# A change to a kernel

A Trainium2 kernel in raw Bass. Each change is traced through the code before it is run; then its result is given, and at the end why.

## The inputs

From the reference program:

~~~python
D_MODEL = 1024
BATCH = 1
SEQ = 256
DEPTH = 1
LRU_WIDTH = 1024
LRU_HEADS = 16
LRU_HEAD_DIM = LRU_WIDTH // LRU_HEADS
LRU_CONV = 4
LRU_C = 8.0
HYENA_WIDTH = 1024
HYENA_ORDER = 2
HYENA_CONV = 3
FILTER_EMB = 33
FILTER_BANDS = (FILTER_EMB - 1) // 2
FILTER_HIDDEN = 64
DECAY_FAST = 0.3
DECAY_SLOW = 1.5
DECAY_TARGET = 1e-2
N_BRANCHES = 2
IN_COLS = 2 * LRU_WIDTH + (HYENA_ORDER + 1) * HYENA_WIDTH + N_BRANCHES * D_MODEL
N_EXPERTS = 16
CAPACITY_FACTOR = 2
D_FF_EXPERT = 2 * D_MODEL
EPS = 1e-6
DEPTH_2 = 2
CHUNK = 64
N_MEM = 256
HEAD_DIM = 64
A_HEADS = 6
A_WIDTH = A_HEADS * HEAD_DIM
A_DECAY_LORA = 32
A_ICLR_LORA = 32
A_VRES_LORA = 32
A_GATE_LORA = 64
A_GN_EPS = 64e-5
A_PROJ = 3 * A_WIDTH + A_DECAY_LORA + A_ICLR_LORA + A_GATE_LORA
B_HEADS = 6
B_WIDTH = B_HEADS * HEAD_DIM
B_PREV_CHUNKS = 8
B_BAND = (B_PREV_CHUNKS + 1) * CHUNK
REL_MAX = 256
N_REL = CHUNK - 1 + REL_MAX + 1
C_GROUPS = 4
C_GROUP_DIM = 64
C_WIDTH = C_GROUPS * C_GROUP_DIM
X_HEADS = 4
def setup_inputs(seed=0):
    out = dict(first_inputs(seed))
    for name, value in second_inputs(seed + 1).items():
        if name != "x":
            out[name + "_2"] = value
    return out
def setup_inputs(seed=0):
    import zlib
    import numpy as np
    out = dict(_drawn_inputs(seed))
    spreads = {}
    factors = {'g_mix': 3.905,
     'lru_b_r': 8.0,
     'lru_b_i': 8.0,
     'conv_b_b': 8.0,
     'filt_b1': 5.806,
     'filt_b2': 2.816,
     'filt_freq': 8.0,
     'g_ffn': 3.399,
     'g_final': 4.459,
     'a_k_k_2': 8.0,
     'a_gn_b_2': 6.207,
     'b_q_gain_2': 5.756,
     'b_k_gain_2': 5.164,
     'norm_cross_2': 4.269,
     'norm_mem_2': 2.908,
     'x_q_gain_2': 4.378,
     'x_k_gain_2': 4.433}
    for name, (base, spread) in spreads.items():
        noise = np.random.default_rng([zlib.crc32(name.encode()), seed]).standard_normal(out[name].shape)
        drawn = base * np.exp(spread * noise) if base else spread * noise
        out[name] = __import__('jax').numpy.asarray(drawn.astype(out[name].dtype))
    for name, factor in factors.items():
        out[name] = (out[name] * factor).astype(out[name].dtype)
    return out
~~~

## The kernel

This version passes the check below. Parts that the changes do not touch are left out, as marked.

~~~python
import math
from contextlib import ExitStack
import numpy as np
import concourse.bass as bass
from concourse import mybir
F32 = mybir.dt.float32
F32R = mybir.dt.float32r
ALU = mybir.AluOpType
ACT = mybir.ActivationFunctionType
AXX = mybir.AxisListType.X
P = 128
T = 256
TT = T // P
D = 1024
KD = D // P
SLOT = 2048
RING = 4
ERING = 16
ESLOTS = 24
PAIR = 2 * ESLOTS
EXPERTS, CAP, FE = 16, 32, 2048
EPS = 1e-6
LAYERS = 2
# ... lines 24 to 26 left out
HP = AW // P
# ... lines 28 to 34 left out
    cols, at = {}, 0
# ... lines 36 to 50 left out
    cols, at = {}, 0
# ... lines 52 to 93 left out
    tt = np.linspace(0.0, 1.0, T, dtype=f4)[:, None]
# ... lines 95 to 97 left out
    lo, hi = math.log(1e-2) / 1.5, math.log(1e-2) / 0.3
    deltas = np.abs(np.linspace(lo, hi, D, dtype=f4))[None, :]
    return {"consts": c, "dft": dft.astype(f4), "zT": np.ascontiguousarray(z.T.astype(f4)), "deltas": deltas.astype(f4)}
def stream_plan():
    plan = []
    for part, first, count in (("a_x", 0, 4), ("hy_v", 8, 4), ("hy_x1", 12, 4), ("hy_x2", 16, 4),
                               ("a_gate", 4, 4), ("gates", 20, 8)):
        plan += [(part, i, "w_in", first + i) for i in range(count)]
    for part in ("w_a_out", "w_b_out", "w_o"):
        plan += [(part, i, part, i) for i in range(4)]
    moe = len(plan)
    after = []
    def ffn(l, which):
        for f in range(FSTEPS + 1):
# ... lines 112 to 114 left out
            if f:
                after.append(((which, l, "down", f - 1), f - 1, f"{which}_wo", (l, f - 1)))
    for l in range(LAYERS):
# ... lines 118 to 125 stand in the diff
    return plan, moe, after
class Banks:
    def __init__(self, plan, banks, sems):
        self.banks, self.sems, self.reader, self.count, self.at = banks, sems, [], [], {}
        seen = {"act": 0, "dve": 0, None: 0}
        for g, (key, reader) in enumerate(plan):
# ... lines 132 to 138 left out
    def was_read(self, eng, key):
        g = self.at[key]
        eng.wait_ge(self.sems[self.reader[g]], self.count[g])
    def claim(self, pe, key):
        g = self.at[key]
        assert g == self.next, (key, g, self.next)
        self.next += 1
        if g >= 4 and self.reader[g - 4]:
            pe.wait_ge(self.sems[self.reader[g - 4]], self.count[g - 4])
        return self.banks[g % 4]
def dense_plan():
    plan = []
    for part, count, reader in (("a_x", 4, "dve"), ("hy_v", 4, "dve"), ("hy_x1", 4, "dve"), ("hy_x2", 4, "dve"),
                                ("a_gate", 4, "act"), ("gates", 8, "act"),
                                ("w_a_out", 4, "dve"), ("w_b_out", 4, "dve"), ("w_o", 4, "dve")):
        plan += [((part, i), reader) for i in range(count)]
    plan += [(("moe", i), None) for i in range(4)]
    def ffn(l, which):
        for f in range(FSTEPS):
            plan.append(((which, l, "gate", f), "dve"))
# ... lines 159 to 166 stand in the diff
def small_plan():
    plan = []
    def add(reader, *key):
        plan.append((key, reader))
    add("act", "norm", "g_mix")
    for part in ("v", "x1"):
# ... lines 173 to 175 left out
        for kind in range(2):
# ... lines 177 to 180 left out
    for n in range(2):
        for tt in range(TT):
# ... lines 183 to 191 left out
                    add("dve", "spec_u", n, half, f, im)
# ... lines 193 to 198 stand in the diff
            add("act", "h_tok", tt, i)
# ... lines 200 to 202 left out
    for l in range(LAYERS):
# ... lines 204 to 221 left out
        for kind in range(3):
# ... lines 223 to 228 left out
        for tt in range(TT):
# ... lines 230 to 244 left out
                add("dve", "y", l, tt, p)
# ... lines 246 to 255 stand in the diff
                add("dve", "xscore", l, h, it)
# ... lines 257 to 264 left out
def program(nc, A, out):
    ctx = ExitStack()
    with ctx:
        def sb(name, shape, dt=F32):
            return ctx.enter_context(nc.sbuf_tensor(name, shape, dt))
# ... lines 270 to 274 left out
        def S(name):
            if name not in sems:
                sems[name] = ctx.enter_context(nc.semaphore(name))
            return sems[name]
        PCOL, npc = param_columns()
        CCOL, ncc = constant_columns()
        par = sb("par", [P, npc])
# ... lines 282 to 284 left out
        sq = sb("sq", [P, KD, T])
        rstd = sb("rstd", [P, T])
        tiny = sb("tiny", [P, 64])
        v_first = sb("v_first", [P, HP, T])
# ... lines 289 to 291 left out
        hx, h_hi, h_lo = shared("hx", 2 * KD * T, [("h_hi", [P, KD, T]), ("h_lo", [P, KD, T])])
        h = sq
        SCR = 96 * 256
        scr, halves = shared("scr", SCR, [("halves", [P, 2 * KD * T])])
        ctx.enter_context(nc.sbuf_tensor("scr_rest", [P, SCR - 2 * KD * T], F32))
        psd = [ctx.enter_context(nc.psum_tensor(f"psd{i}", [P, 512], F32)) for i in range(4)]
        psx = [ctx.enter_context(nc.psum_tensor(f"psx{i}", [P, 512], F32)) for i in range(4)]
        def at(kib, *shape, parts=P):
            n = math.prod(shape)
            v = scr[0:parts, int(kib * 256):int(kib * 256) + n]
            assert kib * 256 + n <= SCR
            names = " ".join("abcd"[:len(shape)])
            return v if len(shape) == 1 else v.rearrange(
                f"p ({names}) -> p {names}", **{k: s for k, s in zip("abcd", shape)})
        def pc(name, i=0, lo=0, hi=P):
            return par[lo:hi, PCOL[name] + i:PCOL[name] + i + 1]
        def cst(name, n):
            return con[:, CCOL[name]:CCOL[name] + n]
        ident, ones, bones = cst("ident", P), cst("ones", P), cst("bones", P)
        eps_col = con[:, CCOL["eps"]:CCOL["eps"] + 1]
        gneps_col = con[:, CCOL["gneps"]:CCOL["gneps"] + 1]
        plan, MOE, after = stream_plan()
# ... lines 314 to 326 left out
        slots_done = S("slots_done")
        x_done = S("small_done")
        d_read = {"act": S("dense_read_act"), "dve": S("dense_read_dve")}
        x_read = {"act": S("small_read_act"), "dve": S("small_read_dve")}
        DB = Banks(dense_plan(), psd, d_read)
        XB = Banks(small_plan(), psx, x_read)
        def slot_of(key):
            return SN[key if key in SN else (key, key[3])]
        def d_ready(eng, key):
            eng.wait_ge(slots_done, slot_of(key) + 1)
            return DB.bank(key)
        def x_ready(eng, *key):
            eng.wait_ge(x_done, XB.at[key] + 1)
            return XB.bank(key)
# ... lines 341 to 353 left out
        def cut_ahead(cutter, key):
            n = slot_of(key)
            last = max(s for s in dense_slots if (s < MOE) == (n < MOE))
            cutter.upto(min(dense_slots[min(dense_at[n] + 2, len(dense_slots) - 1)], last))
        def prime(cutter, key):
            cutter.upto(dense_slots[dense_at[slot_of(key)] + 1])
        def m2(bank):
            return bank[:, :].rearrange("p (m t) -> p m t", m=2)
        def tri(bank, n=P):
# ... lines 363 to 369 stand in the diff
                eng.wait_ge(h_ready, 4 * NORMS.index(part) + i + 1)
            elif part in ("moe_acc", "ffn1", "ffn2"):
# ... lines 372 to 389 left out
        aff, lg, slots = at(15, TT, 16), at(15.25, TT, 16), at(15.5, TT, 16)
# ... lines 391 to 397 stand in the diff
        al, rt, be, kt = at(39, HP, T), at(42, HP, T), at(45, HP, T), at(48, HP, T)
# ... lines 399 to 401 left out
        MATS = {n: [at(63 + 1.5 * (2 * i + p), HP, P) for p in range(2)] for i, n in enumerate(
# ... lines 403 to 412 left out
        probT = at(81, 6, 3, P)
# ... lines 414 to 427 stand in the diff
        @block.tensor
        def _(pe):
            act_halves = (h_hi, h_lo)
            def done(ins):
                ins.then_inc(x_done, 1)
            def cut(n, **kw):
                j = dense_at[n]
                pe.wait_ge(lo_cut, 2 * j + 1)
                name = list(kw)[0]
                return [w[j % 2][:, :].rearrange(f"p ({name} c) -> p {name} c", **kw) for w in (w_hi, w_lo)]
            def rest_cut(n):
                pe.wait_ge(lo_cut, 2 * dense_at[n] + 2)
            def three(o, w, a, start, stop, **kw):
                for i, (u, v) in enumerate(((0, 0), (0, 1), (1, 0))):
                    mm = pe.matmul(o, w[u], a[v], start=start and i == 0, stop=stop and i == 2, **kw)
                return mm
# ... lines 444 to 465 left out
            def dense(key, rhs=act_halves, g=None, ready=None, tiles=2):
                b = m2(DB.claim(pe, key))
                w = cut(slot_of(key), k=KD)
                for m in range(tiles):
                    for k in range(KD):
                        if g is not None and m == 0 and k % 2 == 0:
                            pe.wait_ge(h_ready, 4 * NORMS.index(g) + k // 2 + 1)
                        if ready and m == 0 and k % 2 == 0:
                            pe.wait_ge(S(ready[0]), ready[1] + k // 2 + 1)
                        if m == 0 and k == KD // 2:
                            rest_cut(slot_of(key))
                        c = slice(m * P, (m + 1) * P)
                        mm = three(b[:, m, :], [v[:, k, c] for v in w], [v[:, k, :] for v in rhs],
                                   k == 0, k == KD - 1)
                mm.then_inc(slots_done, 1)
# ... lines 481 to 567 left out
            for n in range(2):
# ... lines 569 to 597 left out
                for i in range(4):
# ... lines 599 to 609 left out
                    done(mm)
            pe.wait_ge(S("z_cut"), 1)
# ... lines 612 to 617 stand in the diff
                for k in range(KD):
                    if tt == 0 and k % 2 == 0:
                        pe.wait_ge(h_ready, 4 * NORMS.index("g_ffn") + k // 2 + 1)
# ... lines 621 to 632 left out
            for tt in range(TT):
                mm = pe.transpose(psd[2][0:16, tt * P:(tt + 1) * P], aff[:, tt, :], ident)
# ... lines 635 to 642 stand in the diff
            mm.then_inc(S("slots_turned"), 1)
            XB.was_read(pe, ("h_tok", 1, 1))
            turn = psd[0][:, :].rearrange("p (b n) -> p b n", b=4)
            def landed(pair, s):
# ... lines 647 to 653 stand in the diff
                    for tt in range(TT):
                        mm = pe.matmul(psd[0][:, k * CAP:(k + 1) * CAP], h_tok[:, tt, k * P:(k + 1) * P],
# ... lines 656 to 671 left out
                for tt in range(TT):
                    mm = pe.transpose(psd[1][:, tt * P:(tt + 1) * P],
                                      weighted[:, tt, :, :].rearrange("p j c -> p (j c)"), ident)
                mm.then_inc(S("PT_made"), 1)
                pe.wait_ge(S("actT"), 2 * pair + e + 1)
                for t in range(0, 8, 2):
                    for q in (t, t + 1):
                        landed(pair, first + 16 + q)
                    for half in range(2):
                        for j in range(4):
                            n, kt_ = first + 16 + t + j // 2, 2 * t + j
                            mm = pe.matmul(psd[2 + half][32 * j:32 * j + 32, :],
                                           actT[:, kt_ % 4, 32 * (kt_ // 4):32 * (kt_ // 4) + 32],
                                           down_rows(n)[:, j % 2, half * 512:(half + 1) * 512], start=(t == 0), stop=(t == 6),
# ... lines 686 to 699 stand in the diff
# ... lines 700 to 891 left out
                for name, src, flag in (("mean", yy, "y_ready"), ("var", sq[:, 0:3, :], "yc_sq"),
                                        ("bonus", e1, "rk_ready")):
                    pe.wait_ge(S(flag), l + 1)
                    for i in range(2):
                        b = m2(XB.claim(pe, (name, l, i)))
# ... lines 897 to 943 stand in the diff
# ... lines 944 to 955 left out
                for hd in range(4):
                    b = m2(XB.claim(pe, ("xatt", l, hd)))
                    XB.was_read(pe, ("xprob_tr", l, hd))
                    for c in range(2):
                        for mt in range(2):
                            mm = pe.matmul(b[:, c, :], xv[:, mt, (2 * hd + c) * P:(2 * hd + c + 1) * P],
# ... lines 962 to 968 stand in the diff
            def read(ins):
                ins.then_inc(x_read["act"], 1)
            def copy(o, i):
                return act.activation(o, i, ACT.Copy)
# ... lines 973 to 988 left out
            def cut_acts(src, hi, pieces_=range(4), mid=None):
                for i in pieces_:
                    two = slice(2 * i, 2 * i + 2)
                    cut_act(src[:, two, :], hi[:, two, :])
                if mid:
                    mid()
            def norm(g, part=None, l=None, src=None, hi=h_hi, each=None, between=None, before_cut=None, mid=None):
# ... lines 996 to 1010 left out
                if before_cut:
# ... lines 1012 to 1024 stand in the diff
                    x_made(act, part, l, i)
# ... lines 1026 to 1035 stand in the diff
            def ffn(which, l):
# ... lines 1037 to 1114 left out
            for i in range(4):
# ... lines 1116 to 1121 stand in the diff
            act.drain().then_inc(S("aff_exp"), 1)
            for tt in range(TT):
# ... lines 1124 to 1131 stand in the diff
                    act.wait_ge(S("turned"), 2 * pair + e + 1)
# ... lines 1133 to 1138 stand in the diff
                cutter.upto(slot_of(first))
                late_norm(f"norm_ffn1{l}", "ffn2" if l else "g_final", l - 1 if l else None, first, True)
                ffn("ffn1", l)
                first = (("mix_in", l), 0)
                cutter.upto(slot_of(first))
                late_norm(f"norm_mix{l}", "ffn1", l, first, True)
# ... lines 1145 to 1226 left out
                act.activation(sq[:, 0:3, :], yy, ACT.Square).then_inc(S("yc_sq"), 1)
                cut_acts(ycat, h_hi, (2, 3))
                for i in range(2):
# ... lines 1230 to 1260 stand in the diff
                    act.wait_ge(S("xscore_max"), 4 * l + hd + 1)
# ... lines 1262 to 1265 left out
                    act.drain().then_inc(S("xscore_exp"), 1)
# ... lines 1267 to 1274 stand in the diff
        def _(dve):
            def read(ins):
                ins.then_inc(x_read["dve"], 1)
            def dread(ins):
                ins.then_inc(d_read["dve"], 1)
            def tt_(o, a, b, op):
                return dve.tensor_tensor(o, a, b, op)
# ... lines 1282 to 1294 left out
            def low(src, hi, lo, i, flag):
                two = slice(2 * i, 2 * i + 2)
                cut_act(src[:, two, :], hi[:, two, :], lo[:, two, :]).then_inc(S(flag), 1)
            def cut_acts(src, flag=None, pieces_=range(4)):
                dve.drain().then_inc(S("act_made"), len(pieces_))
                for i in pieces_:
                    two = slice(2 * i, 2 * i + 2)
                    cut_act(src[:, two, :], h_hi[:, two, :], h_lo[:, two, :])
                if flag:
                    dve.drain().then_inc(S(flag), 1)
            def norm(g, dst=None, src=None, halves_=(h_hi, h_lo), before_cut=None, mid=None):
# ... lines 1306 to 1312 left out
                for i in range(5):
                    if i < 4:
                        for k in (2 * i, 2 * i + 1):
                            ins = dve.scalar_tensor_tensor(out=dst[:, k, :], in0=src[:, k, :], scalar=pc(g, k),
                                                           in1=rstd[:, :], op0=ALU.mult, op1=ALU.mult)
                        ins.then_inc(S("act_made") if halves_ else h_ready, 1)
                    if i and halves_:
                        two = slice(2 * i - 2, 2 * i)
# ... lines 1321 to 1341 stand in the diff
                dve.drain()
# ... lines 1343 to 1357 left out
                def evict(i):
                    b = m2(x_ready(dve, which, l, i))
                    read(dve.scalar_tensor_tensor(out=x[:, 2 * i:2 * i + 2, :], in0=b, scalar=0.5,
                                                  in1=x[:, 2 * i:2 * i + 2, :], op0=ALU.mult, op1=ALU.add))
# ... lines 1362 to 1579 left out
            for tt in range(TT):
# ... lines 1581 to 1587 stand in the diff
                for tt in range(TT):
                    tt_(weighted[:, tt, :, :],
                        onehot[:, tt, bass.ds(2 * pair + e, 1), :].broadcast_to([P, 4, CAP]),
                        aff[:, tt, bass.ds(2 * pair + e, 1)].unsqueeze(2).broadcast_to([P, 4, CAP]), ALU.mult)
                dve.drain()
                dve.wait_ge(slots_done, PAIR * pair + first + 16)
                dve.wait_ge(S("sg_e"), 2 * pair + e + 1)
                tt_(act_e, psd[1][:, :], sg_e, ALU.mult).then_inc(S("act_e"), 1)
                dve.wait_ge(S("PT_made"), 2 * pair + e + 1)
# ... lines 1597 to 1605 stand in the diff
            norm("g_final", x, halves_=None)
            for l in range(LAYERS):
                if l == 0:
                    first = ("ffn1", l, "gate", 0)
# ... lines 1610 to 1777 left out
                for i in range(2):
                    b, m = m2(x_ready(dve, "bonus", l, i)), 2 - i
                    two = slice(2 * i, 2 * i + m)
# ... lines 1781 to 1785 left out
# ... lines 1786 to 1812 stand in the diff
# ... lines 1813 to 1830 left out
                for hd in range(4):
                    b = x_ready(dve, "xatt", l, hd)
# ... lines 1833 to 1846 stand in the diff
                    ffn("ffn2", l)
        @block.gpsimd
        def _(pool):
            def load(dst, src, flag):
                pool.dma_start(dst, src).then_inc(S(flag), 16)
# ... lines 1852 to 1871 left out
            load(w3h[:, :, :, :], w3[0], "w3_in0")
# ... lines 1873 to 1879 stand in the diff
                load(rbias[:, :, :], A["rel_bias"][l].rearrange("p (h n) -> p h n", h=6), f"att_in{l}")
# ... lines 1881 to 1915 left out
                else:
# ... lines 1917 to 1923 stand in the diff
        def _(sp):
            def slot(n, src, words=SLOT):
                if n >= RING:
                    sp.wait_ge(lo_cut, 2 * (n - RING + 1))
                sp.dma_start(ring[n % RING][:, 0:words], src).then_inc(land[n % RING], 16)
# ... lines 1929 to 1943 left out
            for s in range(ERING):
                if s == ERING_SCR:
                    sp.wait_ge(S("z_cut"), 1)
                elif s == ERING_SCR + 5:
                    sp.wait_ge(S("merged"), 4)
                elif ERING_RING <= s < ERING_RING + RING:
                    sp.wait_ge(lo_cut, 2 * (MOE - RING + s - ERING_RING + 1))
                elif s == ERING_CUT:
                    sp.wait_ge(slots_done, MOE - 1)
# ... lines 1953 to 1965 stand in the diff
                    sp.wait_ge(slots_done, FREE + ERING_RING + m + 1)
                else:
                    sp.wait_ge(lo_cut, 2 * (dense_at[n - RING] + 1))
                src, words = A[name][l, i], SLOT
# ... lines 1970 to 1992 left out
    PCOL, npc = param_columns()
# ... lines 1994 to 2007 left out
        for kind, name in enumerate(("lru_w_r", "lru_w_i")):
# ... lines 2009 to 2027 left out
        "mix_out": np.stack([tiles(w) for w in a["w_out_2"]]),
        "x_wkv": np.stack([tiles(w) for w in a["x_wkv_2"]]),
# ... lines 2030 to 2040 left out
    A, arrays = {}, {}
    for name, v in feed.items():
        arrays[f"in_{name}"] = np.ascontiguousarray(v)
        A[name] = nc.dram_tensor(f"in_{name}", v.shape, F32, kind="ExternalInput").ap()
# ... lines 2045 to 2048 left out
~~~

## The check

Each version is built for the chip and then run in the instruction-level simulator with its race detector on. The run must end, and the outputs must be finite and agree with the reference within bounds. A version can fail by a data race, a semaphore race, a deadlock, NaN or inf, wrong values, a read of memory that it has not written, or a refusal by the build. The simulator fills memory that was never written with NaN and refuses most reads of bytes that still belong to an earlier tile.

## Change 1, to the kernel above

~~~diff
--- before.py
+++ after.py
@@ -118,8 +118,6 @@
         ffn(l, "ffn1")
         after += [(("mix_in", l), i, "mix_in", (l, i)) for i in range(11)]
         after += [(("mix_out", l), i, "mix_out", (l, i)) for i in range(4)]
-        after += [(("x_k", l), i, "x_wkv", (l, i)) for i in range(4)]
-        after += [(("x_v", l), i, "x_wkv", (l, 4 + i)) for i in range(4)]
         after += [(("x_q", l), i, "x_wq", (l, i)) for i in range(4)]
         after += [(("x_o", l), i, "x_wo", (l, i)) for i in range(4)]
         ffn(l, "ffn2")
@@ -159,8 +157,8 @@
             plan.append(((which, l, "up", f), "dve"))
     for l in range(LAYERS):
         ffn(l, "ffn1")
-        for part, count, reader in (("mix_in", 11, "dve"), ("mix_out", 4, "dve"), ("x_k", 4, "act"),
-                                    ("x_v", 4, "act"), ("x_q", 4, "act"), ("x_o", 4, "dve")):
+        for part, count, reader in (("mix_in", 11, "dve"), ("mix_out", 4, "dve"), ("x_q", 4, "dve"),
+                                    ("x_o", 4, "dve")):
             plan += [(((part, l), i), reader) for i in range(count)]
         ffn(l, "ffn2")
     return plan
@@ -193,6 +191,7 @@
         for i in range(4):
             add("dve", "inv", n, i)
     add("act", "norm", "g_ffn")
+    add("act", "norm_mem")
     add("dve", "router")
     for tt in range(TT):
         for i in range(2):
@@ -246,10 +245,7 @@
         for x, r in (("mean", "dve"), ("var", "act"), ("bonus", "dve")):
             for i in range(2):
                 add(r, x, l, i)
-        add("act", "norm", f"norm_mem{l}")
         add("act", "norm", f"norm_cross{l}")
-        for i in range(2):
-            add("act", "xnorm", l, "k", i)
         add("act", "xnorm", l, "q", 0)
         for h in range(4):
             for it in range(2):
@@ -363,7 +359,7 @@
             return bank[:, 0:HP * n].rearrange("p (q n) -> p q n", q=HP)
         NORMS = ["g_mix", "g_ffn", "g_final"]
         for l in range(LAYERS):
-            NORMS += [f"norm_ffn1{l}", f"norm_mix{l}", f"norm_mem{l}", f"norm_cross{l}", f"norm_ffn2{l}"]
+            NORMS += [f"norm_ffn1{l}", f"norm_mix{l}", f"norm_cross{l}", f"norm_ffn2{l}"]
         sq_ready, h_ready = S("sq_ready"), S("h_ready")
         def x_made(eng, part, l, i):
             if part == "g_final":
@@ -391,7 +387,11 @@
         sg_e, act_e, actT, ye = at(16, 512), at(18, 512), at(20, 4, P), at(22, 2, 512)
         wk, msk, slotT, ones16 = (at(26 + i, T, parts=16) for i in range(4))
         top8 = at(30, 8, parts=16)
-        wr = at(46, KD, EXPERTS)
+        wr = v_first[:, 0, 0:KD * EXPERTS].rearrange("p (k e) -> p k e", k=KD)
+        mem, mem_sq, rmem = at(40, KD, T), at(22, 2, 2, T), at(31, T)
+        mem_n, kv_w = (x, sq), at(32, SLOT)
+        kv_st, k_sq, k_rs, k_gain = at(26, 512), at(28, 2, T), at(30, T), at(15.75, LAYERS, 2)
+        kv = nc.dram_tensor("kv", (LAYERS, 8, P, 512), F32, kind="Internal").ap()
         sg, fa = at(0, 2, 2, T), at(4, 2, 2, T)
         fa_hi, fa_lo = (halves[:, i * 1024:(i + 1) * 1024].rearrange("p (f i t) -> p f i t", f=2, i=2) for i in (2, 3))
         ycat, pb, ts = at(0, 8, T), at(8, NPB, T), at(29, 10, T)
@@ -414,14 +414,13 @@
         up, wa, wb = at(45, 2, 16 + T), at(48, 2, 16 + T), at(51, 2, 16 + T)
         poolw = at(90, 2, P)
         mn_hi, mn_lo = (halves[:, i * 2048:(i + 1) * 2048].rearrange("p (k t) -> p k t", k=KD) for i in (0, 1))
-        xk, xv, xq = at(16, 8, T), at(24, TT, D), at(32, 8, T)
+        xk, xv, xq = at(64, 8, T), at(80, TT, D), at(32, 8, T)
         xprob, xpT, xo = at(40, 8, T), at(48, 4, 2, T), at(56, 8, T)
         vdn, vup, vtmp = at(92.5, HP, 32), at(93, AW, parts=32), at(94.5, T, parts=32)
-        memT, sqk, sqq = at(64, 8, T), at(56, 8, T), at(72, 8, T)
-        rs4 = memT[:, 0:4, :]
+        sqq = at(72, 8, T)
         late_sq = at(16, 8, T)
-        squares_of = {g: late_sq for g in NORMS if g.startswith(("norm_ffn", "norm_mix"))}
-        SUMMED = [g for g in NORMS if g in squares_of or g.startswith("norm_cross")]
+        squares_of = {g: late_sq for g in NORMS if g.startswith(("norm_ffn", "norm_mix", "norm_cross"))}
+        SUMMED = [g for g in NORMS if g in squares_of]
         squares_summed = S("squares_summed")
         by_token = rstd[:, :].unsqueeze(1).broadcast_to([P, 2, T])
         block = ctx.enter_context(nc.Block())
@@ -612,6 +611,11 @@
             for i in range(4):
                 dense(("w_b_out", i))
             then_norm("w_o", "g_ffn", ("merged", 0), (mn_hi, mn_lo))
+            b = XB.claim(pe, ("norm_mem",))
+            pe.wait_ge(S("mem_squared"), 1)
+            for i in range(2):
+                mm = pe.matmul(b[:, 0:T], ones, mem_sq[:, 0, i, :], start=(i == 0), stop=(i == 1))
+            done(mm)
             b = XB.claim(pe, ("router",))
             pe.wait_ge(S("wr_in"), 16)
             for tt in range(TT):
@@ -635,8 +639,9 @@
             mm.then_inc(S("aff_turned"), 1)
             acc = [m2(XB.claim(pe, ("moe_acc", i))) for i in range(4)]
             for k in range(KD):
-                pe.matmul(acc[k // 2][:, k % 2, :], ident, x[:, k, :], start=(k % 2 == 0), stop=False,
-                          skip_group_check=True)
+                mm = pe.matmul(acc[k // 2][:, k % 2, :], ident, x[:, k, :], start=(k % 2 == 0), stop=False,
+                               skip_group_check=True)
+            mm.then_inc(S("x_moved"), 1)
             pe.wait_ge(S("slotT"), 1)
             for tt in range(TT):
                 mm = pe.transpose(psd[3][:, tt * 16:tt * 16 + 16], slotT[:, tt * P:(tt + 1) * P], ident[0:16, 0:16])
@@ -647,7 +652,7 @@
                 pe.wait_ge(e_land[s % ERING], pair * (16 * PAIR // ERING) + 16 * (s // ERING + 1))
             def down_rows(s):
                 return e_ring[s % ERING].rearrange("p (i c) -> p i c", i=2)
-            def expert(pair, e):
+            def expert(pair, e, keys):
                 first = e * ESLOTS
                 pe.wait_ge(S("onehot"), 1)
                 for k in range(KD):
@@ -686,14 +691,32 @@
                                            skip_group_check=True)
                             if half == 1 and j >= 2:
                                 mm.then_inc(slots_done, 1)
+                pe.wait_ge(S("mem_normed"), 1)
+                pe.wait_ge(S("kv_w_landed"), 32 * pair + 16 * e + 16)
+                w = kv_w.rearrange("p (k c) -> p k c", k=KD)
+                for m in range(2):
+                    tile = slice(m * P, (m + 1) * P)
+                    for k in range(KD):
+                        a, b = (w[:, k, tile], mem_n[e][:, k, :]) if keys else (mem_n[e][:, k, tile], w[:, k, :])
+                        mm = pe.matmul(m2(psd[0])[:, m, :], a, b, start=(k == 0), stop=(k == KD - 1))
+                mm.then_inc(S("kv_made"), 1)
                 pe.wait_ge(S("PT_ready"), 2 * pair + e + 1)
                 pe.wait_ge(S("ye_ready"), 4 * pair + 2 * e + 2)
                 for k in range(KD):
+                    if keys and k == KD // 2:
+                        pe.wait_ge(S("k_squared"), 2 * pair + e + 1)
+                        for m in range(2):
+                            mm = pe.matmul(psd[1][:, 0:T], ones, k_sq[:, m, :], start=(m == 0), stop=(m == 1))
+                        mm.then_inc(S("k_summed"), 1)
                     pe.matmul(acc[k // 2][:, k % 2, :], ye[:, k // 4, (k % 4) * P:(k % 4 + 1) * P], PT,
                               start=False, stop=False, skip_group_check=True)
-            with pe.Fori(0, EXPERTS // 2) as pair:
-                for e in range(2):
-                    expert(pair, e)
+                pe.wait_ge(S("kv_read"), 2 * pair + e + 1)
+                if keys:
+                    pe.wait_ge(S("k_root"), 2 * pair + e + 1)
+            for keys in (True, False):
+                with pe.Fori(0 if keys else 4, 4 if keys else 8) as pair:
+                    for e in range(2):
+                        expert(pair, e, keys)
             pe.drain().then_inc(x_done, 4)
             norm("g_final")
             for l in range(LAYERS):
@@ -897,47 +920,23 @@
                         for m in range(2 if i == 0 else 1):
                             mm = pe.matmul(b[:, m, :], bones, src[:, 2 * i + m, :], start=True, stop=True)
                         done(mm)
-                norm(f"norm_mem{l}")
                 pe.wait_ge(S("mix_cat"), l + 1)
                 for i in range(4):
                     dense((("mix_out", l), i))
                 for i in range(4):
-                    dense((("x_k", l), i), (mn_hi, mn_lo), f"norm_mem{l}" if i == 0 else None)
-                    if i == 1:
+                    dense((("x_q", l), i), (mn_hi, mn_lo), g=f"norm_cross{l}" if i == 0 else None)
+                    if i == 0:
                         norm(f"norm_cross{l}")
-                for i in range(4):
-                    if i == 1:
-                        for n in range(2):
-                            b = m2(XB.claim(pe, ("xnorm", l, "k", n)))
-                            pe.wait_ge(S("x_sq"), 8 * l + 2 * n + 2)
-                            for m in range(2):
-                                for c in range(2):
-                                    mm = pe.matmul(b[:, m, :], ones, sqk[:, 4 * n + 2 * m + c, :],
-                                                   start=(c == 0), stop=(c == 1))
-                            done(mm)
-                    key = (("x_v", l), i)
-                    b = m2(DB.claim(pe, key))
-                    w = cut(slot_of(key), k=KD)
-                    for tt in range(TT):
-                        for k in range(KD):
-                            if tt == 0 and k == KD // 2:
-                                rest_cut(slot_of(key))
-                            mm = three(b[:, tt, :], [v[:, k, tt * P:(tt + 1) * P] for v in (mn_hi, mn_lo)],
-                                       [v[:, k, :] for v in w], k == 0, k == KD - 1)
-                    mm.then_inc(slots_done, 1)
-                for i in range(4):
-                    dense((("x_q", l), i), g=f"norm_cross{l}" if i == 0 else None)
                 b = XB.claim(pe, ("xnorm", l, "q", 0))
                 for hd in range(4):
-                    pe.wait_ge(S("x_sq"), 8 * l + 4 + hd + 1)
+                    pe.wait_ge(S("x_sq"), 4 * l + hd + 1)
                     for it in range(TT):
                         j = 2 * hd + it
                         for c in range(2):
                             mm = pe.matmul(b[:, j:j + 1], sqq[:, 2 * hd + c, it * P:(it + 1) * P], ones[:, 0:1],
                                            start=(c == 0), stop=(c == 1))
                 done(mm)
-                pe.wait_ge(S("xk_ready"), l + 1)
-                DB.was_read(pe, (("x_q", l), 3))
+                pe.wait_ge(S(f"kv_in{l}"), 80)
                 for hd in range(4):
                     for it in range(TT):
                         b = XB.claim(pe, ("xscore", l, hd, it))
@@ -962,7 +961,7 @@
                                            xpT[:, hd, mt, :], start=(mt == 0), stop=(mt == 1))
                     done(mm)
                 for i in range(4):
-                    dense((("x_o", l), i), ready=None if i else ("xo_cut", 4 * l))
+                    dense((("x_o", l), i), (mn_hi, mn_lo), ready=None if i else ("xo_cut", 4 * l))
                 ffn("ffn2", l)
         @block.scalar
         def _(act):
@@ -1012,13 +1011,7 @@
                     before_cut()
                 if hi is not None:
                     cut_acts(h, hi, mid=mid)
-            def scaled_hi(g, i):
-                pieces[0] += 1
-                ffn_pieces[0] += 1
-                for k in (2 * i, 2 * i + 1):
-                    ins = act.activation(h_hi[:, k, :], x[:, k, :], ACT.Copy, scale=pc(g, k))
-                ins.then_inc(S("act_hi_cut"), 1)
-            def late_norm(g, part, l, first, early, each=None):
+            def late_norm(g, part, l, first, early, each=None, hi=h_hi):
                 for i in range(4):
                     if each:
                         each(i)
@@ -1026,10 +1019,9 @@
                     two = slice(2 * i, 2 * i + 2)
                     act.activation(late_sq[:, two, :], x[:, two, :], ACT.Square).then_inc(sq_ready, 1)
                     if early:
-                        scaled_hi(g, i)
+                        cut_acts(h, hi, (i,))
                 if not early:
-                    for i in range(4):
-                        scaled_hi(g, i)
+                    cut_acts(h, hi)
                 prime(cutter, first)
                 b = x_ready(act, "norm", g)
                 read(act.activation(rstd[:, :], b[:, 0:T], ACT.Sqrt, bias=eps_col, scale=1.0 / D))
@@ -1116,6 +1108,8 @@
                 cut_ahead(cutter, ("w_b_out", i))
                 cut_acts(gated, mn_hi, (i,))
             norm("g_ffn", "w_o", hi=None, each=lambda i: cut_ahead(cutter, ("w_o", i)))
+            b = x_ready(act, "norm_mem")
+            read(act.activation(rmem, b[:, 0:T], ACT.Sqrt, bias=eps_col, scale=1.0 / D))
             act.wait_ge(S("lg_shift"), 1)
             for tt in range(TT):
                 act.activation(aff[:, tt, :], lg[:, tt, :], ACT.Exp, accum_out=tiny[:, tt:tt + 1])
@@ -1124,8 +1118,8 @@
                 for i in range(2):
                     b = x_ready(act, "h_tok", tt, i)
                     read(copy(h_tok[:, tt, i * 512:(i + 1) * 512], b[:, :]))
-            with act.Fori(0, EXPERTS // 2) as pair:
-                for e in range(2):
+            act.drain().then_inc(S("kv_stage_free"), 16)
+            def expert(pair, e, keys):
                     first = MOE + e * ESLOTS
                     act.wait_ge(slots_done, PAIR * pair + first + 8)
                     act.activation(sg_e, psd[0][:, :], ACT.Silu).then_inc(S("sg_e"), 1)
@@ -1133,6 +1127,24 @@
                     copy(actT[:, :, :], psd[0][:, :].rearrange("p (b n) -> p b n", b=4)).then_inc(S("actT"), 1)
                     act.wait_ge(slots_done, PAIR * pair + first + ESLOTS)
                     copy(ye[:, 0, :], psd[2][:, :]).then_inc(S("ye_ready"), 1)
+                    act.wait_ge(S("kv_made"), 2 * pair + e + 1)
+                    if keys:
+                        act.activation(k_sq, m2(psd[0]), ACT.Square).then_inc(S("k_squared"), 1)
+                    act.wait_ge(S("kv_stage_free"), 32 * pair + 16 * e + 16)
+                    copy(kv_st, psd[0][:, :]).then_inc(S("kv_read"), 1)
+                    if keys:
+                        act.wait_ge(S("k_summed"), 2 * pair + e + 1)
+                        act.activation(k_rs, psd[1][:, 0:T], ACT.Sqrt, bias=eps_col,
+                                       scale=1.0 / 256).then_inc(S("k_root"), 1)
+                        act.wait_ge(S("k_scaled"), 2 * pair + e + 1)
+                    else:
+                        act.wait_ge(S("kv_read"), 2 * pair + e + 1)
+                    act.dma_start(kv[e, bass.ds(pair, 1), :, :].rearrange("a p c -> (a p) c"),
+                                  kv_st).then_inc(S("kv_stage_free"), 16)
+            for keys in (True, False):
+                with act.Fori(0 if keys else 4, 4 if keys else 8) as pair:
+                    for e in range(2):
+                        expert(pair, e, keys)
             norm("g_final", "moe_acc", hi=None)
             for l in range(LAYERS):
                 first = ("ffn1", l, "gate", 0)
@@ -1230,31 +1242,15 @@
                     b, m = m2(x_ready(act, "var", l, i)), 2 - i
                     read(act.activation(al[:, 2 * i:2 * i + m, :], b[:, 0:m, :], ACT.Sqrt, bias=gneps_col,
                                         scale=1.0 / 64))
-                act.wait_ge(S("mem_in"), 16 * (l + 1))
-                norm(f"norm_mem{l}", src=memT, hi=None)
                 cut_acts(ycat, h_hi, (0, 1))
-                cut_acts(h, mn_hi, mid=lambda: cut_ahead(cutter, (("mix_out", l), 0)))
-                def evict(part, i, dst, squares):
-                    cut_ahead(cutter, ((part, l), i))
-                    b = m2(d_ready(act, ((part, l), i)))
-                    if squares is not None:
-                        act.activation(squares[:, 2 * i:2 * i + 2, :], b, ACT.Square).then_inc(S("x_sq"), 1)
-                    copy(dst, b).then_inc(d_read["act"], 1)
-                def keys(first, last):
-                    for i in range(first, last):
-                        evict("x_k", i, xk[:, 2 * i:2 * i + 2, :], sqk)
-                norm(f"norm_cross{l}", "mix_out", l, each=lambda i: cut_ahead(cutter, (("mix_out", l), i)),
-                     between=lambda: keys(0, 2), mid=lambda: cut_ahead(cutter, (("x_k", l), 2)))
-                keys(2, 4)
+                cut_ahead(cutter, (("mix_out", l), 0))
+                late_norm(f"norm_cross{l}", "mix_out", l, (("x_q", l), 0), True,
+                          each=lambda i: cut_ahead(cutter, (("mix_out", l), i)), hi=mn_hi)
                 for i in range(4):
-                    evict("x_v", i, xv[:, :, i * 256:(i + 1) * 256], None)
-                    if i == 0:
-                        for n in range(2):
-                            b = x_ready(act, "xnorm", l, "k", n)
-                            read(act.activation(rs4[:, 2 * n:2 * n + 2, :], m2(b), ACT.Sqrt, bias=eps_col,
-                                                scale=1.0 / 256))
-                for i in range(4):
-                    evict("x_q", i, xq[:, 2 * i:2 * i + 2, :], sqq)
+                    cut_ahead(cutter, (("x_q", l), i))
+                    DB.was_read(act, (("x_q", l), i))
+                    act.activation(sqq[:, 2 * i:2 * i + 2, :], xq[:, 2 * i:2 * i + 2, :],
+                                   ACT.Square).then_inc(S("x_sq"), 1)
                 b = x_ready(act, "xnorm", l, "q", 0)
                 read(act.activation(rq[:, 0:8], b[:, 0:8], ACT.Sqrt, bias=eps_col, scale=1.0 / 256))
                 for hd in range(4):
@@ -1267,8 +1263,8 @@
                 for hd in range(4):
                     b = x_ready(act, "xprob_tr", l, hd)
                     read(copy(xpT[:, hd, :, :], m2(b)))
-                cut_acts(xo, h_hi)
-                late_norm(f"norm_ffn2{l}", "x_o", l, ("ffn2", l, "gate", 0), False,
+                cut_acts(xo, mn_hi)
+                late_norm(f"norm_ffn2{l}", "x_o", l, ("ffn2", l, "gate", 0), True,
                           each=lambda i: cut_ahead(cutter, (("x_o", l), i)))
                 ffn("ffn2", l)
         @block.vector
@@ -1321,21 +1317,17 @@
                         cut_act(dst[:, two, :], *(v[:, two, :] for v in halves_)).then_inc(h_ready, 1)
                 if mid:
                     mid()
-            def scaled_low(g, i):
-                pieces[0] += 1
-                dve.wait_ge(S("act_hi_cut"), pieces[0])
-                for k in (2 * i, 2 * i + 1):
-                    ins = dve.scalar_tensor_tensor(out=h_lo[:, k, :], in0=x[:, k, :], scalar=pc(g, k),
-                                                   in1=h_hi[:, k, :].bitcast(F32), op0=ALU.mult, op1=ALU.subtract)
-                ins.then_inc(h_ready, 1)
-            def late_norm(g, evict, first, early):
+            def late_norm(g, evict, first, early, halves_=(h_hi, h_lo)):
                 for i in range(4):
                     evict(i)
                     dve.drain()
+                    for k in (2 * i, 2 * i + 1):
+                        ins = dve.tensor_scalar(h[:, k, :], x[:, k, :], pc(g, k), None, ALU.mult)
+                    ins.then_inc(S("act_made"), 1)
                     if early and i:
-                        scaled_low(g, i - 1)
+                        low(h, *halves_, i - 1, "h_ready")
                 for i in range(3 if early else 0, 4):
-                    scaled_low(g, i)
+                    low(h, *halves_, i, "h_ready")
                 prime(cutter, first)
                 XB.was_read(dve, ("norm", g))
                 dve.reciprocal(rstd[:, :], rstd[:, :])
@@ -1581,7 +1573,12 @@
                 tt_(onehot[:, tt, :, :], cst("iota", CAP).unsqueeze(1).broadcast_to([P, EXPERTS, CAP]),
                     slots[:, tt, :].unsqueeze(2).broadcast_to([P, EXPERTS, CAP]), ALU.is_equal)
             dve.drain().then_inc(S("onehot"), 1)
-            def expert(pair, e):
+            XB.was_read(dve, ("norm_mem",))
+            dve.reciprocal(rmem, rmem).then_inc(S("mem_root"), 1)
+            for l in range(LAYERS):
+                tt_(k_gain[:, l, :], *(par[:, PCOL[f"x_{n}_gain{l}"]:PCOL[f"x_{n}_gain{l}"] + 2] for n in "qk"),
+                    ALU.mult)
+            def expert(pair, e, keys):
                 first = MOE + e * ESLOTS
                 dve.wait_ge(S("xs_made"), 2 * pair + e + 1)
                 dve.tensor_copy(xs[:, :, :].rearrange("p k c -> p (k c)"), psd[0][:, 0:T]).then_inc(S("xs_ready"), 1)
@@ -1597,9 +1594,20 @@
                 dve.tensor_copy(PT, psd[1][:, 0:T]).then_inc(S("PT_ready"), 1)
                 dve.wait_ge(slots_done, PAIR * pair + first + ESLOTS)
                 dve.tensor_copy(ye[:, 1, :], psd[3][:, :]).then_inc(S("ye_ready"), 1)
-            with dve.Fori(0, EXPERTS // 2) as pair:
-                for e in range(2):
-                    expert(pair, e)
+                if keys:
+                    dve.wait_ge(S("k_root"), 2 * pair + e + 1)
+                    dve.reciprocal(k_rs, k_rs)
+                    dve.drain()
+                    dve.wait_ge(S("kv_read"), 2 * pair + e + 1)
+                    for m in range(2):
+                        c = slice(m * T, (m + 1) * T)
+                        dve.scalar_tensor_tensor(out=kv_st[:, c], in0=kv_st[:, c], scalar=k_gain[:, e, m:m + 1],
+                                                 in1=k_rs, op0=ALU.mult, op1=ALU.mult)
+                    dve.drain().then_inc(S("k_scaled"), 1)
+            for keys in (True, False):
+                with dve.Fori(0 if keys else 4, 4 if keys else 8) as pair:
+                    for e in range(2):
+                        expert(pair, e, keys)
             for i in range(4):
                 b = m2(x_ready(dve, "moe_acc", i))
                 read(dve.tensor_copy(x[:, 2 * i:2 * i + 2, :], b))
@@ -1786,27 +1794,17 @@
                 dve.drain()
                 tt_(ycat[:, 0:3, :], yy, gg, ALU.mult)
                 cut_acts(ycat, "mix_cat", (0, 1))
-                norm(f"norm_mem{l}", src=memT, halves_=(mn_hi, mn_lo),
-                     mid=lambda: cut_ahead(cutter, (("mix_out", l), 0)))
-                for i in range(4):
-                    cut_ahead(cutter, (("mix_out", l), i))
-                    b = m2(d_ready(dve, (("mix_out", l), i)))
+                cut_ahead(cutter, (("mix_out", l), 0))
+                def evict(part, i):
+                    cut_ahead(cutter, ((part, l), i))
+                    b = m2(d_ready(dve, ((part, l), i)))
                     two = slice(2 * i, 2 * i + 2)
                     dread(tt_(x[:, two, :], b, x[:, two, :], ALU.add))
-                cut_ahead(cutter, (("x_k", l), 1))
-                norm(f"norm_cross{l}", mid=lambda: cut_ahead(cutter, (("x_k", l), 2)))
-                gain = tiny[:, 36:38]
-                tt_(gain, *(par[:, PCOL[f"x_{n}_gain{l}"]:PCOL[f"x_{n}_gain{l}"] + 2] for n in "qk"), ALU.mult)
-                for n in range(2):
-                    cut_ahead(cutter, (("x_v", l), n))
-                    XB.was_read(dve, ("xnorm", l, "k", n))
-                    dve.reciprocal(rs4[:, 2 * n:2 * n + 2, :], rs4[:, 2 * n:2 * n + 2, :])
-                    dve.drain()
-                    for c in range(4 * n, 4 * n + 4):
-                        dve.scalar_tensor_tensor(out=xk[:, c, :], in0=xk[:, c, :], scalar=tiny[:, 36 + c % 2:37 + c % 2],
-                                                 in1=rs4[:, c // 2, :], op0=ALU.mult, op1=ALU.mult)
-                dve.drain().then_inc(S("xk_ready"), 1)
-                cut_ahead(cutter, (("x_q", l), 3))
+                late_norm(f"norm_cross{l}", lambda i: evict("mix_out", i), (("x_q", l), 0), True, (mn_hi, mn_lo))
+                for i in range(4):
+                    cut_ahead(cutter, (("x_q", l), i))
+                    b = m2(d_ready(dve, (("x_q", l), i)))
+                    dread(tt_(xq[:, 2 * i:2 * i + 2, :], b, by_token, ALU.mult))
                 XB.was_read(dve, ("xnorm", l, "q", 0))
                 dve.reciprocal(rq[:, 0:8], rq[:, 0:8])
                 dve.drain()
@@ -1833,14 +1831,9 @@
                     read(dve.tensor_copy(xo[:, 2 * hd:2 * hd + 2, :], m2(b)))
                     dve.drain().then_inc(S("act_made"), 1)
                     if hd:
-                        low(xo, h_hi, h_lo, hd - 1, "xo_cut")
-                low(xo, h_hi, h_lo, 3, "xo_cut")
-                def evict(i):
-                    cut_ahead(cutter, (("x_o", l), i))
-                    b = m2(d_ready(dve, (("x_o", l), i)))
-                    two = slice(2 * i, 2 * i + 2)
-                    dread(tt_(x[:, two, :], b, x[:, two, :], ALU.add))
-                late_norm(f"norm_ffn2{l}", evict, ("ffn2", l, "gate", 0), False)
+                        low(xo, mn_hi, mn_lo, hd - 1, "xo_cut")
+                low(xo, mn_hi, mn_lo, 3, "xo_cut")
+                late_norm(f"norm_ffn2{l}", lambda i: evict("x_o", i), ("ffn2", l, "gate", 0), True)
                 if l < LAYERS - 1:
                     ffn("ffn2", l, f"norm_ffn1{l + 1}", ("ffn1", l + 1, "gate", 0))
                 else:
@@ -1873,7 +1866,26 @@
             x_ready(pool, "taps", 0, 1, 1, 1)
             load(w3h[:, :, :, :], w3[1], "w3_in1")
             pool.wait_ge(S("z_tok"), 4)
-            load(wr[:, :, :], A["w_router"].rearrange("(k p) e -> p k e", p=P), "wr_in")
+            load(wr, A["w_router"].rearrange("(k p) e -> p k e", p=P), "wr_in")
+            load(mem[:, :, :], A["memT"].rearrange("(k p) t -> p k t", p=P), "mem_in")
+            DB.was_read(pool, ("w_b_out", 3))
+            pool.wait_ge(S("mem_in"), 16)
+            for i in range(4):
+                two = mem[:, 2 * i:2 * i + 2, :]
+                pool.tensor_tensor(mem_sq[:, min(i, 1), :, :], two, two, ALU.mult)
+                if i:
+                    pool.drain()
+                    pool.tensor_tensor(mem_sq[:, 0, :, :], mem_sq[:, 0, :, :], mem_sq[:, 1, :, :], ALU.add)
+                    pool.drain()
+            pool.drain().then_inc(S("mem_squared"), 1)
+            pool.wait_ge(S("mem_root"), 1)
+            pool.tensor_tensor(mem, mem, rmem.unsqueeze(1).broadcast_to([P, KD, T]), ALU.mult)
+            pool.drain()
+            pool.wait_ge(S("x_moved"), 1)
+            for l in range(LAYERS):
+                for k in range(KD):
+                    pool.tensor_scalar(mem_n[l][:, k, :], mem[:, k, :], pc(f"norm_mem{l}", k), None, ALU.mult)
+            pool.drain().then_inc(S("mem_normed"), 1)
             for l in range(LAYERS):
                 sum_squares(f"norm_ffn1{l}")
                 DB.was_read(pool, ("ffn1", l, "gate", 0))
@@ -1917,7 +1929,12 @@
                     pool.tensor_copy(vf, v_)
                 pool.drain().then_inc(S("v_made"), 1)
                 XB.was_read(pool, ("RY", l, 1, HP - 1))
-                load(memT[:, :, :], A["memT"].rearrange("(k p) t -> p k t", p=P), "mem_in")
+                pool.wait_ge(S("kv_stage_free"), 16 + 16 * EXPERTS)
+                load(xk[:, :, :].rearrange("p (i m) t -> p i (m t)", m=2), kv[l, 0:4].rearrange("i p c -> p i c"),
+                     f"kv_in{l}")
+                for i in range(4):
+                    load(xv[:, :, i * 256:(i + 1) * 256], kv[l, 4 + i].rearrange("p (t c) -> p t c", t=TT),
+                         f"kv_in{l}")
                 sum_squares(f"norm_cross{l}")
                 sum_squares(f"norm_ffn2{l}")
         @block.sync
@@ -1953,13 +1970,26 @@
                 elif s == ERING_CUT + 2:
                     sp.wait_ge(slots_done, MOE)
                 expert_slot(s, 0)
+            def kv_slot(l, j):
+                sp.dma_start(kv_w, A["x_wkv"][l, bass.ds(j, 1), :, :].rearrange("a p c -> (a p) c")).then_inc(
+                    S("kv_w_landed"), 16)
+            kv_slot(0, 0)
             with sp.Fori(0, EXPERTS // 2 - 1) as pair:
                 for s in range(ERING, PAIR + ERING):
                     sp.wait_ge(slots_done, PAIR * pair + (MOE + s - ERING + 1))
                     expert_slot(s, pair)
+                    if s == ESLOTS + ERING - 1:
+                        sp.wait_ge(S("kv_made"), 2 * pair + 1)
+                        kv_slot(1, pair)
+                    if s == PAIR + ERING - 1:
+                        sp.wait_ge(S("kv_made"), 2 * pair + 2)
+                        kv_slot(0, pair + 1)
             for s in range(ERING, PAIR):
                 sp.wait_ge(slots_done, PAIR * (EXPERTS // 2 - 1) + MOE + s - ERING + 1)
                 expert_slot(s, EXPERTS // 2 - 1)
+                if s == ESLOTS + ERING - 1:
+                    sp.wait_ge(S("kv_made"), EXPERTS - 1)
+                    kv_slot(1, EXPERTS // 2 - 1)
             for m, (_, _, name, (l, i)) in enumerate(after):
                 n = AFTER + m
                 if m < RING:
~~~

### Trace

1. The hunks in order.
   - Stream and dense plans: `x_k`, `x_v` leave; `x_q` is now read by `dve`.
   - Small plan: `norm_mem` enters after `g_ffn`; per-layer `norm_mem` and `xnorm k` leave.
   - `NORMS` loses `norm_mem{l}`.
   - Scratch: `wr` in `v_first`, `mem` 40-48, `mem_sq` 22-26, `rmem` 31-32, `kv_w` 32-40, `kv_st` 26-28, `k_sq` 28-30, `k_rs` 30-31, `k_gain` 15.75, DRAM `kv`; `xk` 64-72, `xv` 80-88.
   - PE: memory norm, `x_moved`, K/V matmuls in `psd[0]`, sums in `psd[1]`, split Fori, shorter cross block, `x_o` on `mn_*`.
   - Act and DVE: K/V staging, `late_norm` through `h`, `x_q` scaled by `rstd`.
   - Pool: memory squares, scaling, `kv` loads. SP: `kv_slot`.

2. Bank plans. PE claims `norm g_ffn`, `norm_mem`, `router`, then `h_tok`, which is the order of `small_plan`. `moe_acc` takes four consecutive keys, hence four distinct banks. Each layer drops eight dense keys, a multiple of 4. In the cross block the claims run `norm_cross`, `xnorm q`, `xscore`, again as listed. The assert in `claim` holds on these lines.

3. Does `mem_n = (x, sq)` destroy live data? PE copies `x` into `acc` by identity matmuls, and the last one increments `x_moved`. The Trainium skill's TensorE page says MATMULs complete in program order, so the router and `h_tok` reads of `sq` are also finished. Pool waits for `x_moved` before writing either tensor. `x` returns from `moe_acc` after `pe.drain().then_inc(x_done, 4)`. This closes.

4. Memory norm. Trip i=0 writes `mem_sq[0]`; i=1 writes `mem_sq[1]`, drains, adds, drains; i=3 ends with chunks 0,2,4,6 and 1,3,5,7 folded into two tiles. PE adds both with `ones`. Act takes the root into `rmem`, DVE inverts it after `was_read`, and pool waits for `mem_root`. PE does not wait for `mem_normed` until the first expert, by when DVE has passed `onehot`. No cycle.

5. SP handoff of `kv_w`.
   - Pair 0: `kv_slot(0,0)` gives 16, which PE e=0 awaits. At s=39 SP waits `kv_made` 1 and loads (1,0), giving 32, the wait of e=1. At s=63 it waits 2 and loads (0,1), giving 48.
   - Pair 3: the e=0 wait is 96+16=112; six loads precede and the seventh makes 112.
   - Pair 7: s=39 in the tail waits 15 and loads (1,7), giving 256 = 32*7+16+16.
   Could SP block on `kv_made` while PE needs an expert slot? The s=39 wait on `slots_done` already means expert 0 consumed slot 23, and its K/V matmul needs only landed `kv_w` and `mem_normed`. At s=63 all 48 slots of the pair are consumed. It closes, with one load in flight on the semaphore.

6. PSUM in the expert. `psd[0]` was last read by act for `actT`, and PE waited for `actT`. K/V groups m=0 and m=1 run one after the other; the second `start` clears bits of a finished group, leaving its data. The next expert's write to `psd[0]` follows PE's `kv_read` wait, and act's Square precedes the copy on the same queue. `psd[1]` is overwritten by sums after `PT_ready`; act reads it and PE waits for `k_root`. No two engines meet in one bank on these lines.

7. Cross-engine waits for keys. Act: `kv_made`, Square, `kv_stage_free`, copy, `k_summed`, root, `k_scaled`, DMA. PE: `kv_made`, `PT_ready`, `ye_ready`, `k_squared`, sum, `kv_read`, `k_root`. DVE: `ye_ready`, `k_root`, `kv_read`, scale. Act gives its `ye_ready` before waiting for `kv_made`, and DVE gives `PT_ready` and its own `ye_ready` before `k_root`. Acyclic. The value half has only `kv_made`, stage, copy, own `kv_read`, DMA.

8. `kv_stage_free` is raised by 16 from `act.drain()` and afterwards by DMAs. The skill's DMA page asks for a dedicated semaphore that is 0 at its first DMA use. Is a wait ambiguous? The first wait, 16, is met before any DMA exists; the wait at pair 0 e=1 is 32 with one DMA outstanding. Pool waits 272 = 16+16*16. Numerically each wait has one meaning, though the zero-at-first-use advice is broken, so a little risk remains.

9. Layout of the values. For keys the output is feature by token, and `kv[l, i]` reloads as `(m t)` into `xk` chunk 2i+m. For values the output is token tile by 256 features and reloads at `i*256`. Pair 0-3 is keys and 4-7 values, matching old slots i and 4+i. The K root covers two feature chunks with scale 1/256, and `k_gain` is the q by k product as before. Five loads give the `kv_in` wait of 80.

10. Small scratch. `slots` ends at 15.625, below `k_gain` at 15.75. `kv_st` and `k_sq` cover `wk`, `msk`, `slotT`, `ones16`; their first write follows `kv_made`, after PE waited for `onehot` and did the `slotT` transposes. `top8` sits under `k_rs`, dead too. `ye` over `mem_sq` is written after PE's norm sum. `kv_w` is issued after SP waited for `slots_done` MOE, if slot `ERING_CUT + 2` lies in the initial run. Other tenants of 22-48 during the Hyena phase are in left-out lines.

11. `late_norm`. DVE writes `h`, increments `act_made`, then runs `low` for the preceding piece; act cuts piece i after its square. DVE's `low` i-1 waits only for act's piece i-1, whose `h` is already written. `h_ready` rises four times per norm, matching the shortened `NORMS`. `sq` last held `yc_sq`, whose PE reads precede `mix_out`. `mn_hi` overlaps `ycat`, but the first cut waits for DVE's `act_made`, issued after DVE's `ycat` cut and mix eviction. Using `mn_*` for `x_q` and `x_o` also keeps early cuts away from operands that a running dense reads.

12. Removed wait: `DB.was_read(pe, x_q 3)`. PE waits `x_sq` 4l+4; act raises that only after `DB.was_read(act, x_q 3)`, so `xq` is complete. `by_token` uses inverted `rstd`, followed by the `dve.drain()` that remains. Scaling by token before the q norm restores true q, so `rq` keeps its eps meaning.

13. Loads of `xk` and `xv`. The range 64-72 held `memT`, loaded at the same point. `xv` 80-88 overlaps `probT` 81-90. Is the last `probT` read before `RY(l,1,HP-1)` was read? The order of the attention steps is in left-out lines, so no finding can rest on it. The previous `xv`, at 24-32, was written much later, so this is the tightest new placement. Layer 1's load follows layer 0's reads by a whole layer.

14. Weighing. No certain fault appears in the printed code: counts, banks, shapes and staging all close. The riskiest visible access is pool overwriting `x`, closed by `pool.wait_ge(S("x_moved"), 1)`. Residual risk lies in a scratch race at 80-88 or at 40-48, where `mem` is loaded after only `z_tok`, and less in the mixed semaphore. The forecast is a pass.

Verdict before the run: it passes the check (chance of passing: 69 in 100).

### Result

The version failed with a data race.

~~~text
RaceCondition: Single-core race (core 0)
WRITE(scr) without proper synchronization with prior op READ(scr) that updates kv_stage_free to 272, but this WRITE only waited on kv_stage_free >= 256. The prior op is SDMA packets on HWDGE queue of Activation (qActDynamicHW) engines 0,1,2,3,4,5,6,7,8,9,10,11,12,13,14,15 (#15 on engine 0).
Prior Instruction I-14768 : ACT DMACopy out=[dt.float32@kv_set:R[Activation_tmp_14766][[512, 128], [1, 512]], R64[Activation_bcreg1_lo:Activation_bcreg1_hi]] in=[dt.float32@scr_set+6656:[[24576, 128], [1, 512]], R64[Activation_bcreg1_lo:Activation_bcreg1_hi]] queue=qActDynamicHW mode=Copy oob_is_err=True cce_op=AluOpType.bypass single_packet=False ant_dge_precooked=True  update:S[kv_stage_free]+=16
Current Instruction I-17784 : DVE TensorTensor wait:S[slots_done]>=467 out=[dt.float32@scr_set+6656:[[24576, 128], [1, 512]]] in=[dt.float32@psd3_set:[[512, 128], [1, 512]], dt.float32@rstd_set:[[256, 128], [0, 2], [1, 256]]] op=AluOpType.mult  update:S[dense_read_dve]++1
~~~

## Trying a fix

The message pairs two accesses at `scr` word 6656, which is 26 KiB, the start of `kv_st`. The earlier is act's last `dma_start` from `kv_st`, whose completion lifts `kv_stage_free` to 272: 16 from the drain and 16 for each of 16 experts. The later is a DVE multiply by `rstd` from `psd3`, likely the `mix_in` eviction into chunks 18 and 19 of `pb`. Act's wait before its last copy counts 32*7+16+16 = 256, so only the first fifteen DMAs are known finished. The change's new `kv_st` placement and asynchronous read set this off; only pool waits for 272, much later. DVE needs that full count before scratch is reused. A wait ahead of its `moe_acc` evictions supplies it, and consumers of the new `x` inherit it.

~~~diff
--- before.py
+++ after.py
@@ -1609,4 +1609,5 @@
                     for e in range(2):
                         expert(pair, e, keys)
+            dve.wait_ge(S("kv_stage_free"), 16 + 16 * EXPERTS)
             for i in range(4):
                 b = m2(x_ready(dve, "moe_acc", i))
~~~

DVE now waits for all 272 increments before it evicts `moe_acc`, so its later write at 26 KiB follows the last DMA's read. Act issues that value DMA after `kv_made` and its own `kv_read`, without needing anything DVE does past the wait, so no cycle arises. No space or count changes. The main risk is a second fault hidden behind this one, above all `xv` at 80-88 against `probT`. Chance of passing: 66 in 100.

The patched version passed the check.

The pass confirms that DVE's missing wait was the fault; the patched version was not run on a chip. The patch cures it: the last read of `kv_st` now finishes before DVE evicts `moe_acc`. It gives up that DMA's overlap with those evictions and `g_final`. A later place on DVE, still ahead of the write at 26 KiB, was not tried, and part of the lines between is left out. Naming `mix_in` and `pb` rested on left-out lines, and the try said likely.

## Why change 1 failed

The deciding rule comes from the message, and the Trainium skill's DMA page agrees: only the full completion increment shows that a DMA has finished. Issuing it, or a count that covers the DMAs before it, orders no compute write after its read of SBUF.

Before the change the printed tenants of these bytes for the routing and the experts were `wk` and `msk`, and the printed expert loops issued no DMA out of scratch. Act read the banks with its own instructions, whose completion PE waited for, directly or through DVE.

A late read would put wrong values into `kv`. A whole FFN lies between, so a chip would probably not show it; not run.

The trace in hindsight. Step 8 went wrong. It noted "Pool waits 272 = 16+16*16" and asked only whether each semaphore value was unambiguous. It never asked which engine rewrites 26-28 KiB before that pool wait. Step 10 checked only entry to the staging area, `wk` to `ones16` before `kv_st`, and not exit from it.

The printed alias `pb = at(8, NPB, T)` shows that a chunk 18 of `pb` would start on `kv_st`. The printed act loop ends in a `dma_start` with no wait after it, followed by `norm("g_final", "moe_acc", hi=None)`. Step 7 likewise listed act's chain as ending in "DMA" and closed on acyclicity alone.

Step 14 placed the residual scratch risk at 80-88 and 40-48 KiB, neither of which was this fault, and the patched version passed with both as they were. Its statement that "staging" closes was false, and so was its forecast of a pass.

To carry over. When a loop stages data through reused SBUF and waits for the previous DMA only before each refill, find who waits for the last trip's DMA. Order that wait before the next tenant's first write, on the writing engine or one it hears from.
